# A change to a kernel

A Trainium2 kernel in raw Bass. Each change is traced through the code before it is run; then its result is given, and at the end why.

## The inputs

From the reference program:

~~~python
D_MODEL = 2048
BATCH = 1
SEQ = 256
DEPTH = 2
CHUNK = 64
RET_WIDTH = D_MODEL // 2
RET_HEADS = 4
RET_HEAD_DIM = RET_WIDTH // RET_HEADS
ROPE_BASE = 10000.0
RET_GN_EPS = 1e-5
RWKV_WIDTH = D_MODEL - RET_WIDTH
RWKV_HEAD_DIM = 64
RWKV_HEADS = RWKV_WIDTH // RWKV_HEAD_DIM
RWKV_LN_EPS = 64e-5
DECAY_RANK = _rwkv_lora_rank(1.8, 0.5)
ICLR_RANK = _rwkv_lora_rank(1.8, 0.5)
VRES_RANK = _rwkv_lora_rank(1.3, 0.5)
GATE_RANK = _rwkv_lora_rank(0.6, 0.8)
RET_IN = 4 * RET_WIDTH
RWKV_IN = 3 * RWKV_WIDTH + DECAY_RANK + ICLR_RANK + GATE_RANK
EVEN_IN = RET_IN + RWKV_IN
LRU_WIDTH = D_MODEL
LRU_BLOCK = 256
LRU_BLOCKS = LRU_WIDTH // LRU_BLOCK
CONV_WIDTH = 4
LRU_C = 8.0
D_FF = 4 * D_MODEL
NORM_EPS = 1e-6
N_EVEN = (DEPTH + 1) // 2
N_ODD = DEPTH // 2
kernel_name = 'hybrid_retention_rwkv7_rglru_trunk'
~~~

The reference program's inputs, by name, type and shape:

~~~text
x: float32 [1, 256, 2048]
ev_norm: float32 [1, 2048]
ev_w_in: float32 [1, 2048, 7456]
ev_w_out: float32 [1, 2048, 2048]
rw_mu: float32 [1, 3360]
rw_w0: float32 [1, 1024]
rw_w2: float32 [1, 64, 1024]
rw_a0: float32 [1, 1024]
rw_a2: float32 [1, 64, 1024]
rw_g2: float32 [1, 160, 1024]
rw_k_k: float32 [1, 1024]
rw_k_a: float32 [1, 1024]
rw_r_k: float32 [1, 16, 64]
rw_lnx_w: float32 [1, 1024]
rw_lnx_b: float32 [1, 1024]
rw_v0: float32 [0, 1024]
rw_v1: float32 [0, 1024, 32]
rw_v2: float32 [0, 32, 1024]
od_norm: float32 [1, 2048]
od_w_in: float32 [1, 2048, 4096]
od_conv_w: float32 [1, 4, 2048]
od_conv_b: float32 [1, 2048]
od_gx_w: float32 [1, 8, 256, 256]
od_gx_b: float32 [1, 2048]
od_ga_w: float32 [1, 8, 256, 256]
od_ga_b: float32 [1, 2048]
od_lam: float32 [1, 2048]
od_w_out: float32 [1, 2048, 2048]
ff_norm: float32 [2, 2048]
ff_w1: float32 [2, 2048, 8192]
ff_w2: float32 [2, 8192, 2048]
final_norm: float32 [2048]
~~~

## The kernel

This version passes the check below. Parts that the changes do not touch are left out, as marked.

~~~python
from contextlib import ExitStack
import concourse.bass as bass
from concourse import mybir
ALU = mybir.AluOpType
ACT = mybir.ActivationFunctionType
AX_X = mybir.AxisListType.X
F32 = mybir.dt.float32
F32R = mybir.dt.float32r
P = 128
T = 256
HALVES = T // P
D = 2048
KT = D // P
WIDE = 512
# ... lines 15 to 17 left out
CHUNK = 64
NCHUNK = T // CHUNK
RET_W = 1024
RET_HEADS = 4
RW_BLOCKS = 8
LEVELS = 6
# ... lines 24 to 30 left out
RW_EPS = 64e-5
DECAY_C = 0.6065306597126334
# ... lines 33 to 40 left out
CIDENT, CONES, CLEVEL, CSTRICT, CINCL, CSEG = 0, 128, 256, 256 + 128 * LEVELS, 384 + 128 * LEVELS, 448 + 128 * LEVELS
NCONST = CSEG + 256
def trunk(nc, x_in, params, consts, cossin, rdecay, ev_w_in, ev_w_out, rw_w2, rw_a2, rw_g2, od_w_in, gx_w, ga_w,
          od_w_out, ff_w1, ff_w2, final_norm, out):
    ctx = ExitStack()
    with ctx:
        def sb(name, shape, dt=F32, scope=ctx):
            return scope.enter_context(nc.sbuf_tensor(name, shape, dt))
        sems = {}
        def sem(name):
            if name not in sems:
                sems[name] = ctx.enter_context(nc.semaphore(name))
            return sems[name]
# ... lines 54 to 76 left out
        con = lasting("con", [P, NCONST])
# ... lines 78 to 80 left out
        stg = lasting("stg", [P, 2, HALVES, WIDE])
# ... lines 82 to 88 left out
        hidB_hi, hidB_lo = (at_b(n, [P, KT // 2, T], F32R) for n in ("hidB_hi", "hidB_lo"))
# ... lines 90 to 92 left out
        rw = Region(early.at)
        lora_in = rw("lora_in", [P, 4, T])
        lora_w = rw("lora_w", [P, 3, P])
        half_bias = rw("half_bias", [P, 2, RW_BLOCKS])
        def diagonal(name):
            return rw(name, [P, NCHUNK, P])
        v_bd, beta_bd, key_bd, kappa_bd = (diagonal(n) for n in ("v_bd", "beta_bd", "key_bd", "kappa_bd"))
        v_tok, key_tok, beta_tok = (diagonal(n) for n in ("v_tok", "key_tok", "beta_tok"))
        level_a, inv_t, seen_v = (diagonal(n) for n in ("level_a", "inv_t", "seen_v"))
        seen_y = rw("seen_y", [P, 2, NCHUNK, CHUNK])
# ... lines 103 to 108 stand in the diff
        table_d = rt("table_d", [P, 2, HALVES, T])
        table_cs = rt("table_cs", [P, HALVES, 2, P])
        rot_q, rot_k = (rt(n, [P, 4, HALVES, P]) for n in ("rot_q", "rot_k"))
# ... lines 112 to 122 left out
        acc = [ctx.enter_context(nc.psum_tensor(f"acc{i}", [P, WIDE], F32)) for i in range(4)]
        tp = [ctx.enter_context(nc.psum_tensor(f"tp{i}", [P, WIDE], F32)) for i in range(4)]
        def pcol(name, k):
            return par[:, COLS[name][0] + k:COLS[name][0] + k + 1]
        def xT(kt):
# ... lines 128 to 132 left out
        hi_ready, lo_ready, unit_used = sem("hi_ready"), sem("lo_ready"), sem("unit_used")
        t_done = [sem("t_done0"), sem("t_done1")]
        x_landed, x_updated, ssq_done = sem("x_landed"), sem("x_updated"), sem("ssq_done")
        stg_written, squared, t_hi, lhs_ready, z_ready = (sem("stg_written"), sem("squared"), sem("t_hi"),
# ... lines 137 to 145 left out
        def split_hi(act, n, j, wide=WIDE):
            act.wait_ge(raw_landed[j % RING], 16 * (2 * n + j // RING + 1))
            wait_count(act, unit_used, 8 * n + j - RING + 1)
            act.activation(w_hi[:, j % RING, :, 0:wide], raw[:, j % RING, :, 0:wide], ACT.Copy).then_inc(hi_ready, 1)
        def split_lo(dve, n, j, wide=WIDE):
            dve.wait_ge(hi_ready, 8 * n + j + 1)
            dve.tensor_tensor(w_lo[:, j % RING, :, 0:wide], raw[:, j % RING, :, 0:wide],
                              w_hi[:, j % RING, :, 0:wide], ALU.subtract).then_inc(lo_ready, 1)
        def multiply_part(pe, n, part, lhs, bank, wide=WIDE):
            j, kt, h = part // 4, part // 2, part % 2
            if part % 4 == 0:
                pe.wait_ge(lo_ready, 8 * n + j + 1)
            hi, lo = lhs(kt)
            o, tok = acc[2 * bank + h][:, 0:wide], slice(h * P, (h + 1) * P)
            wh, wl = w_hi[:, j % RING, kt % KU, 0:wide], w_lo[:, j % RING, kt % KU, 0:wide]
            nc.tensor.matmul(o, hi[:, tok], wh, start=(kt == 0), stop=False)
            nc.tensor.matmul(o, hi[:, tok], wl, start=False, stop=False)
            last = nc.tensor.matmul(o, lo[:, tok], wh, start=False, stop=(kt == KT - 1))
            if part % 4 == 3:
                last.then_inc(unit_used, 1)
# ... lines 166 to 294 left out
        def dve_finish_norm(dve, g):
            if g["post"] == "x" and g["col"] == 3 * WIDE and g.get("summed", True):
                dve.wait_ge(std_ready, g["norm"])
                dve.reciprocal(rstd[:, :], rstd[:, :]).then_inc(rstd_ready, 1)
# ... lines 299 to 325 left out
        def residual(c, k, gain, q=0, last=True):
            return dict(n=c["n"] + k, bank=k % 2, post="x", col=k * WIDE, transposed=last and gain is not None, gain=gain,
                        summed=last, wide=WIDE, tused=c["tused"][k % 2] + k // 2, xu=c["xu"] + k, xs=c["xs"] + k,
                        thi=c["thi"] + 4 * k, lhs=c["lhs"] + 4 * k, tp=(lhs_ready, c["lhs"] + 4 * max(k - 1, 0)),
                        norm=c["norm"] + 1)
        def mlp_group(c, q, g, gain):
            n, lhs0 = c["n"] + 8 * q, c["lhs"] + 8 * q
            if g < 4:
                free = (x_updated, c["xu"] + 4 * (q - 1) + g + 3) if g < 2 else (stg_written, 2 * (c["stg"] + 4 * q + g - 1))
                return dict(n=n + g, bank=g % 2, post="square", g=g, wide=WIDE, free=free, need=(c["lhs"] - 4, c["lhs"]),
                            tused=c["tused"][g % 2] + 2 * q + g // 2, stg=c["stg"] + 4 * q + g, hid=c["hid"] + 4 * q + g,
                            thi=c["thi"] + 8 * q + 2 * g, lhs=lhs0 + 2 * g, tp=(lhs_ready, lhs0 + 2 * max(g - 1, 0)),
                            norm=c["norm"])
# ... lines 339 to 345 left out
        def mlp(role, eng, layer, c, prev, gain):
            w1, w2 = ff_w1[layer], ff_w2[layer]
            def part(q, g, prev):
# ... lines 349 to 357 left out
            for g in range(1, 8):
                part(QUARTERS - 1, g, mlp_group(c, QUARTERS - 1, g - 1, gain))
            return mlp_group(c, QUARTERS - 1, 7, gain)
        def after_mlp(c, gain):
            t = 4 if gain else 0
            return dict(n=c["n"] + 32, tused=[v + 8 + t // 2 for v in c["tused"]], stg=c["stg"] + 16, hid=c["hid"] + 16,
                        xu=c["xu"] + 16, xs=c["xs"] + 4, thi=c["thi"] + 32 + 4 * t, lhs=c["lhs"] + 32 + 4 * t,
                        norm=c["norm"] + 1)
# ... lines 366 to 374 stand in the diff
            return dve.tensor_copy(z_lora[0:32, 2, :], bank[0:32, 0:T])
        LORA = dict(n=0, bank=0, post="z", wide=LORA_W, free=None, need=(12, 16), tused=2, stg=0, norm=1,
# ... lines 377 to 393 left out
        RET_N, RET_STG = 7, 7
        def once(eng, name, count):
            eng.wait_ge(sem(name), count)
        class Own:
            def __init__(self, eng, name, it=0, per=0):
                self.eng, self.sem, self.base, self.per, self.k = eng, sem(name), it * per, per, 0
            def __call__(self, ins):
                self.k += 1
                ins.then_inc(self.sem, 1)
                self.eng.wait_ge(self.sem, self.base + self.k)
# ... lines 404 to 415 stand in the diff
        def rwkv_zero(dve):
            for t in (v_bd, beta_bd, key_bd, kappa_bd):
                dve.memset(t[:, :, :], 0.0).then_inc(sem("rw_zeroed"), 1)
            for t in (lora_in[64:128, 0, :], lora_in[0:64, 1, :], lora_in[32:64, 3, :], lora_in[64:128, 3, :],
# ... lines 420 to 432 stand in the diff
                dve.tensor_scalar(half_bias[:, i, :], par[:, c0:c0 + RW_BLOCKS], 0.5, None, ALU.mult)\
                   .then_inc(sem("half_bias_ready"), 1)
            once(dve, "z_ready", 14)
# ... lines 436 to 460 stand in the diff
                else:
# ... lines 462 to 507 stand in the diff
                              ALU.mult).then_inc(sem("seen_ready"), 1)
# ... lines 509 to 533 stand in the diff
                    dve.scalar_tensor_tensor(new, tp[0][:, 0:P], end, scaled[:, :], ALU.mult, ALU.add)\
# ... lines 535 to 653 stand in the diff
                mm(tp[2][:, c * P:(c + 1) * P], key_bd[:, c, :], kappa_bd[:, c, :])
                mm(tp[3][:, c * CHUNK:(c + 1) * CHUNK], beta_bd[:, c, :], rho)
                last = mm(tp[3][:, T + c * CHUNK:T + (c + 1) * CHUNK], key_bd[:, c, :], rho)
            last.then_inc(sem("products_done"), 1)
            pe.wait_ge(sem("tokens_ready"), 3 * p + 1)
# ... lines 659 to 683 stand in the diff
                for c in range(NCHUNK):
                    last = mm(tp[1][:, c * P:(c + 1) * P], key_bd[:, c, :], beta_bd[:, c, :])
                last.then_inc(sem("inv_t_done"), 1)
                if l < LEVELS - 1:
# ... lines 688 to 693 stand in the diff
                s, v = state[:, c % 2, :], v_tok[:, c, :]
                if c:
# ... lines 696 to 705 stand in the diff
                    mm(tp[0][:, 0:P], beta_tok[:, c, :], u_bd[:, :], first=False).then_inc(sem("state_done"), 1)
                y = tp[1][:, c * CHUNK:(c + 1) * CHUNK]
                if c:
                    mm(y, s, chunks(rho_t)[:, c, :], last=False)
# ... lines 710 to 745 stand in the diff
            return ret_tok[:, group, :, c0:c1] if half is None else ret_tok[:, group, half, c0:c1]
        def rotate(eng, kind, rot, name):
            cos, sin = table_cs[:, :, 0, :], table_cs[:, :, 1, :]
            products, done = sem(name + "_products"), sem(name + "_rotated")
            for h in range(RET_HEADS):
                t1, t2 = ret_view(kind, h, part=0), ret_view(kind, h, part=1)
                if h:
                    eng.wait_ge(done, 2 * h)
# ... lines 754 to 756 left out
                eng.tensor_tensor(t1, rot[:, 0, :, :], rot[:, 1, :, :], ALU.subtract).then_inc(done, 1)
                eng.tensor_tensor(t2, rot[:, 2, :, :], rot[:, 3, :, :], ALU.add).then_inc(done, 1)
        RET_DONE = 2 * (RET_STG + 8)
        def retention(role, eng):
# ... lines 761 to 772 left out
            elif role == "dve":
# ... lines 774 to 776 left out
                for s in range(RET_HEADS + 2):
# ... lines 778 to 785 left out
                    if 0 <= h < RET_HEADS:
# ... lines 787 to 792 left out
                        eng.tensor_scalar(rdev[:, :], rmean[:, :, 1], RET_EPS, None, ALU.add).then_inc(sem("ret_variance"), 1)
# ... lines 794 to 802 left out
                    if h >= 0:
                        once(eng, "ret_hi", h + 1)
                        eng.tensor_tensor(hidA_lo[:, 2 * h:2 * h + 2, :],
                                          tp[2 * (h % 2)][:, :].rearrange("p (c t) -> p c t", c=2),
                                          hidA_hi[:, 2 * h:2 * h + 2, :], ALU.subtract).then_inc(sem("ret_split"), 1)
# ... lines 808 to 873 left out
        def out_projection(role, eng, c, w, gain, free, tp_first, need, prev=None):
# ... lines 875 to 889 left out
        C_ODD = after_mlp(C_MLP0, "od_norm")
# ... lines 891 to 1085 left out
        block = ctx.enter_context(nc.Block())
# ... lines 1087 to 1133 left out
    cols = [np.eye(P), same]
# ... lines 1135 to 1150 left out
    decay = np.where(seen[None], np.exp(lg[:, None, None] * np.abs(n - m)[None]), 0.0) / 16.0
# ... lines 1152 to 1180 left out
~~~

## The check

Each version is built for the chip and then run in the instruction-level simulator with its race detector on. The run must end, and the outputs must be finite and agree with the reference within bounds. A version can fail by a data race, a semaphore race, a deadlock, NaN or inf, wrong values, a read of memory that it has not written, or a refusal by the build. The simulator fills memory that was never written with NaN and refuses most reads of bytes that still belong to an earlier tile.

## Change 1, to the kernel above

~~~diff
--- before.py
+++ after.py
@@ -103,6 +103,7 @@
         state = rw("state", [P, 2, P])
         scaled, rhs_u, u_bd = (rw(n, [P, P]) for n in ("scaled", "rhs_u", "u_bd"))
         decay = rw("decay", [P, NCHUNK, CHUNK + 1])
+        decay_end = rw("decay_end", [P, NCHUNK])
         extra = rw("extra", [P, 4, T])
         rt = Region(early.at)
         qT, kT = rt("qT", [P, 8, T]), rt("kT", [P, 8, T])
@@ -366,9 +367,9 @@
         z_lora = extra
         def tile(t, i):
             return t[:, i // 4, (i // 2) % 2, (i % 2) * T:(i % 2 + 1) * T]
-        k_t, r_t, v_t, kk_t, b_t, km_t, sq_t, nrm_t = (tile(stg, i) for i in range(8))
+        out_t, cen_t, csq_t, kk_t, b_t, km_t, sq_t, nrm_t = (tile(stg, i) for i in range(8))
         rho_t, em_t = junk[:, 0:T], junk[:, T:2 * T]
-        thw_t, sum_t, iclr_t, outg_t = (extra[:, i, :] for i in range(4))
+        thw_t, sum_t, iclr_t, bon_t = (extra[:, i, :] for i in range(4))
         def lora_move(dve, c, bank):
             if c == 0:
                 return dve.tensor_copy(z_lora[:, 0:2, :], bank[:, :].rearrange("p (c t) -> p c t", c=2))
@@ -404,12 +405,17 @@
             def end(self):
                 assert not self.per or self.k == self.per, self.k
         HEADS = ((slice(0, 64), slice(0, 64)), (slice(64, 128), slice(64, 128)))
+        R_BLOCK, K_BLOCK, V_BLOCK = 0, RW_BLOCKS, 2 * RW_BLOCKS
         def chunks(t):
             return t.rearrange("p (c t) -> p c t", c=NCHUNK)
+        def in_chunks(t):
+            return t.rearrange("p (c n) -> p c n", c=NCHUNK)
         def over_chunks(col, wide=P):
             return con[:, col:col + wide].rearrange("p (o n) -> p o n", o=1).broadcast_to((P, NCHUNK, wide))
         def pcol_at(name, p):
             return par[:, bass.ds(p + COLS[name][0], 1)]
+        def z_at(p, block):
+            return z[:, bass.ds(p + block, 1), :].rearrange("p o t -> p (o t)")
         def mix_difference(dve, own, dst, src, rows=P):
             dve.tensor_tensor(dst[0:rows, 1:T], src[0:rows, 0:T - 1], src[0:rows, 1:T], ALU.subtract).then_inc(own, 1)
             dve.tensor_scalar(dst[0:rows, 0:1], src[0:rows, 0:1], -1.0, None, ALU.mult).then_inc(own, 1)
@@ -420,13 +426,14 @@
                       lora_w[32:64, 2, :], lora_w[64:128, 2, :]):
                 dve.memset(t, 0.0).then_inc(sem("rw_zeroed"), 1)
             dve.memset(decay[:, :, 0:1], 1.0).then_inc(sem("rw_zeroed"), 1)
-        def load_lora(pool, p):
-            landed = sem("lora_landed")
+        def load_front_lora(pool, p):
             cols = bass.ds(p * P, P)
-            pool.dma_start(lora_w[0:64, 0, :], rw_w2[:, cols]).then_inc(landed, 16)
-            pool.dma_start(lora_w[64:128, 0, :], rw_a2[:, cols]).then_inc(landed, 16)
-            pool.dma_start(lora_w[:, 1, :], rw_g2[0:P, cols]).then_inc(landed, 16)
-            pool.dma_start(lora_w[0:32, 2, :], rw_g2[P:P + 32, cols]).then_inc(landed, 16)
+            pool.dma_start(lora_w[0:64, 0, :], rw_w2[:, cols]).then_inc(sem("front_lora_landed"), 16)
+            pool.dma_start(lora_w[64:128, 0, :], rw_a2[:, cols]).then_inc(sem("front_lora_landed"), 16)
+        def load_gate_lora(pool, p):
+            cols = bass.ds(p * P, P)
+            pool.dma_start(lora_w[:, 1, :], rw_g2[0:P, cols]).then_inc(sem("gate_lora_landed"), 16)
+            pool.dma_start(lora_w[0:32, 2, :], rw_g2[P:P + 32, cols]).then_inc(sem("gate_lora_landed"), 16)
         def rwkv_prepare_dve(dve):
             for i, name in enumerate(("w0", "a0")):
                 c0 = COLS[name][0]
@@ -436,25 +443,142 @@
             rows = (P, P, 32)
             for i, (dst, n) in enumerate(zip((kk_t, b_t, km_t), rows)):
                 mix_difference(dve, sem("lora_difference"), dst, z_lora[:, i, :], n)
-            for i, (dst, dif, n) in enumerate(zip((k_t, r_t, v_t), (kk_t, b_t, km_t), rows)):
+            for i, (dst, dif, n) in enumerate(zip((out_t, cen_t, csq_t), (kk_t, b_t, km_t), rows)):
                 once(dve, "lora_difference", 2 * i + 2)
                 mu = par[0:n, COLS["mu"][0] + 24 + i:COLS["mu"][0] + 25 + i]
                 dve.scalar_tensor_tensor(dst[0:n], dif[0:n], mu, z_lora[0:n, i, :], ALU.mult, ALU.add)\
                    .then_inc(sem("lora_mixed"), 1)
-            once(dve, "lora_inputs", 4)
         def rwkv_prepare_act(act):
             once(act, "rw_zeroed", 11)
             once(act, "lora_mixed", 3)
             done = sem("lora_inputs")
-            act.activation(lora_in[0:64, 0, :], k_t[0:64], ACT.Tanh).then_inc(done, 1)
-            act.activation(lora_in[64:128, 1, :], k_t[64:128], ACT.Copy).then_inc(done, 1)
-            act.activation(lora_in[:, 2, :], r_t, ACT.Sigmoid).then_inc(done, 1)
-            act.activation(lora_in[0:32, 3, :], v_t[0:32], ACT.Sigmoid).then_inc(done, 1)
+            act.activation(lora_in[0:64, 0, :], out_t[0:64], ACT.Tanh).then_inc(done, 1)
+            act.activation(lora_in[64:128, 1, :], out_t[64:128], ACT.Copy).then_inc(done, 1)
+            act.activation(lora_in[:, 2, :], cen_t, ACT.Sigmoid).then_inc(done, 1)
+            act.activation(lora_in[0:32, 3, :], csq_t[0:32], ACT.Sigmoid).then_inc(done, 1)
             once(act, "half_bias_ready", 2)
-        def rwkv_pool(pool, p, load):
-            if load:
-                pool.wait_ge(sem("lora_done"), p + 1)
-                load_lora(pool, p + 1)
+        def dve_front_mix(dve, q):
+            if not isinstance(q, int) or q:
+                dve.wait_ge(sem("kappa_ready"), 7 * q)
+                dve.wait_ge(sem("bonus_in"), q)
+            else:
+                once(dve, "lora_mixed", 3)
+            dif = sem("difference")
+            for t, block in ((kk_t, K_BLOCK), (b_t, R_BLOCK), (km_t, V_BLOCK)):
+                mix_difference(dve, dif, t, z_at(q, block))
+            for i, (t, block) in enumerate(((kk_t, K_BLOCK), (b_t, R_BLOCK), (km_t, V_BLOCK))):
+                dve.wait_ge(dif, 6 * q + 2 * i + 2)
+                dve.scalar_tensor_tensor(z_at(q, block), t, pcol_at("mu", q + block), z_at(q, block), ALU.mult, ALU.add)\
+                   .then_inc(sem("mixed"), 1)
+        def dve_front_decay(dve, own, q):
+            dve.wait_ge(sem("tanh_ready"), 2 * q + 1)
+            own(dve.tensor_scalar(thw_t, thw_t, 1.0, None, ALU.add))
+            dve.tensor_tensor_scan(sum_t, con[:, CSEG:CSEG + T], thw_t, 0.0, ALU.mult, ALU.add)\
+               .then_inc(sem("log_decay_ready"), 1)
+            dve.wait_ge(sem("tanh_ready"), 2 * q + 2)
+            own(dve.tensor_scalar(iclr_t, iclr_t, 0.5, 0.5, ALU.mult, ALU.add))
+            dve.wait_ge(sem("mixed"), 3 * q + 3)
+            own(dve.tensor_scalar(km_t, iclr_t, -1.0, pcol_at("k_a", q), ALU.add, ALU.mult))
+            own(dve.scalar_tensor_tensor(km_t, km_t, 1.0, z_at(q, K_BLOCK), ALU.add, ALU.mult))
+        def dve_front_sum(dve, q):
+            dve.wait_ge(sem("kk_sum_done"), q + 1)
+            dve.tensor_scalar(nrm_t, acc[0][:, 0:T], 1e-24, None, ALU.max).then_inc(sem("kk_sum_read"), 1)
+        def dve_front_kk(dve, own, q):
+            dve.wait_ge(sem("kk_root_ready"), q + 1)
+            own(dve.reciprocal(nrm_t, nrm_t))
+            own(dve.scalar_tensor_tensor(kk_t, z_at(q, K_BLOCK), pcol_at("k_k", q), nrm_t, ALU.mult, ALU.mult))
+            own(dve.tensor_tensor(b_t, kk_t, iclr_t, ALU.mult))
+            own.end()
+        def dve_front_keys(dve, q):
+            dve.wait_ge(sem("decay_ready"), 2 * q + 2)
+            for a, b in HEADS:
+                dve.tensor_tensor(beta_bd[a, :, b], chunks(b_t[a]), chunks(em_t[a]), ALU.mult).then_inc(sem("kappa_ready"), 1)
+            for a, b in HEADS:
+                dve.tensor_tensor(key_bd[a, :, b], chunks(km_t[a]), chunks(em_t[a]), ALU.mult).then_inc(sem("kappa_ready"), 1)
+            dve.scalar_tensor_tensor(sq_t, z_at(q, R_BLOCK), pcol_at("r_k", q), km_t, ALU.mult, ALU.mult)\
+               .then_inc(sem("bonus_in"), 1)
+        def dve_front_kappa(dve, q):
+            for a, b in HEADS:
+                dve.tensor_tensor(kappa_bd[a, :, b], chunks(kk_t[a]), decay[a, :, 0:CHUNK], ALU.mult).then_inc(sem("kappa_ready"), 1)
+        def dve_front_rho(dve, q):
+            dve.tensor_tensor(chunks(rho_t), chunks(z_at(q, R_BLOCK)), decay[:, :, 1:CHUNK + 1], ALU.mult)\
+               .then_inc(sem("kappa_ready"), 1)
+        def act_front_square(act, q):
+            act.wait_ge(sem("mixed"), 3 * q + 3)
+            act.activation(b_t, z_at(q, K_BLOCK), ACT.Square, scale=pcol_at("k_k", q)).then_inc(sem("kk_square"), 1)
+        def act_front_tanh(act, q):
+            act.wait_ge(sem("lora_done"), q + 1)
+            act.activation(thw_t, acc[1][:, 0:T], ACT.Tanh, scale=0.5,
+                           bias=half_bias[:, 0, bass.ds(q, 1)]).then_inc(sem("tanh_ready"), 1)
+            act.activation(iclr_t, acc[1][:, T:2 * T], ACT.Tanh, scale=0.5,
+                           bias=half_bias[:, 1, bass.ds(q, 1)]).then_inc(sem("tanh_ready"), 1)
+        def act_front_exp(act, q):
+            act.wait_ge(sem("log_decay_ready"), q + 1)
+            act.activation(decay[:, :, 1:CHUNK + 1], chunks(sum_t), ACT.Exp, scale=-DECAY_C / 2).then_inc(sem("decay_ready"), 1)
+            act.activation(em_t, sum_t, ACT.Exp, scale=DECAY_C / 2).then_inc(sem("decay_ready"), 1)
+        def act_front_root(act, q):
+            act.wait_ge(sem("kk_sum_read"), q + 1)
+            act.activation(nrm_t, nrm_t, ACT.Sqrt).then_inc(sem("kk_root_ready"), 1)
+        def act_front_v(act, q):
+            for a, b in HEADS:
+                act.activation(v_bd[a, :, b], chunks(z_at(q, V_BLOCK)[a]), ACT.Copy).then_inc(sem("v_ready"), 1)
+        def mm(out, lhsT, rhs, first=True, last=True):
+            return nc.tensor.matmul(out, lhsT, rhs, start=first, stop=last)
+        ones = con[:, CONES:CONES + P]
+        def pe_front_lora(pe, q):
+            pe.wait_ge(sem("front_lora_landed"), 32 * (q + 1))
+            if not isinstance(q, int) or q:
+                pe.wait_ge(sem("tanh_ready"), 2 * q)
+            mm(acc[1][:, 0:T], lora_w[:, 0, :], lora_in[:, 0, :])
+            mm(acc[1][:, T:2 * T], lora_w[:, 0, :], lora_in[:, 1, :]).then_inc(sem("lora_done"), 1)
+        def pe_front_sum(pe, q):
+            if not isinstance(q, int) or q > 1:
+                pe.wait_ge(sem("gated"), q - 1)
+            pe.wait_ge(sem("kk_square"), q + 1)
+            mm(acc[0][:, 0:T], ones, b_t).then_inc(sem("kk_sum_done"), 1)
+        def pe_mean(pe, n):
+            pe.wait_ge(sem("bonus_ready"), n + 1)
+            pe.wait_ge(sem("out_copied"), n + 1)
+            mm(acc[0][:, 0:T], ones, out_t).then_inc(sem("mean_done"), 1)
+        def pe_variance(pe, n):
+            pe.wait_ge(sem("gate_lora_landed"), 32 * (n + 1))
+            pe.wait_ge(sem("centred_square"), n + 1)
+            mm(acc[0][:, 0:T], ones, csq_t)
+            mm(acc[0][:, T:2 * T], lora_w[:, 1, :], lora_in[:, 2, :], last=False)
+            mm(acc[0][:, T:2 * T], lora_w[:, 2, :], lora_in[:, 3, :], first=False).then_inc(sem("variance_done"), 1)
+        def dve_centre(dve, n):
+            if not isinstance(n, int) or n:
+                dve.wait_ge(sem("rw_split"), n)
+            dve.wait_ge(sem("mean_done"), n + 1)
+            dve.scalar_tensor_tensor(cen_t, acc[0][:, 0:T], -1.0 / CHUNK, out_t, ALU.mult, ALU.add).then_inc(sem("centred"), 1)
+        def act_centre_square(act, n):
+            act.wait_ge(sem("centred"), n + 1)
+            act.activation(csq_t, cen_t, ACT.Square).then_inc(sem("centred_square"), 1)
+        def dve_variance(dve, n):
+            dve.wait_ge(sem("variance_done"), n + 1)
+            dve.tensor_scalar(csq_t, acc[0][:, 0:T], 1.0 / CHUNK, RW_EPS, ALU.mult, ALU.add).then_inc(sem("variance_ready"), 1)
+        def act_deviation(act, n):
+            act.wait_ge(sem("variance_ready"), n + 1)
+            act.activation(csq_t, csq_t, ACT.Sqrt).then_inc(sem("deviation_ready"), 1)
+        def dve_gate(dve, n):
+            own = Own(dve, "norm_own", n, 4)
+            dve.wait_ge(sem("deviation_ready"), n + 1)
+            own(dve.reciprocal(csq_t, csq_t))
+            own(dve.tensor_tensor(cen_t, cen_t, csq_t, ALU.mult))
+            own(dve.tensor_scalar(cen_t, cen_t, pcol_at("lnx_w", n), pcol_at("lnx_b", n), ALU.mult, ALU.add))
+            dve.wait_ge(sem("bonus_ready"), n + 1)
+            own(dve.tensor_tensor(cen_t, cen_t, bon_t, ALU.add))
+            dve.tensor_tensor(cen_t, cen_t, acc[0][:, T:2 * T], ALU.mult).then_inc(sem("gated"), 1)
+            own.end()
+        def act_result_hi(act, n):
+            act.wait_ge(sem("gated"), n + 1)
+            act.activation(hidB_hi[:, bass.ds(n, 1), :].rearrange("p o t -> p (o t)"), cen_t, ACT.Copy).then_inc(sem("rw_hi"), 1)
+        def dve_result_lo(dve, n):
+            dve.wait_ge(sem("rw_hi"), n + 1)
+            dve.tensor_tensor(hidB_lo[:, bass.ds(n, 1), :].rearrange("p o t -> p (o t)"), cen_t,
+                              hidB_hi[:, bass.ds(n, 1), :].rearrange("p o t -> p (o t)"), ALU.subtract)\
+               .then_inc(sem("rw_split"), 1)
+        def rwkv_pool(pool, p, gate, front):
             for l in range(1, LEVELS):
                 if l == 1:
                     pool.wait_ge(sem("inv_start"), p + 1)
@@ -462,46 +586,25 @@
                     pool.wait_ge(sem("y_done"), 5 * p + l - 1)
                 pool.tensor_tensor(level_a[:, :, :], v_bd[:, :, :], over_chunks(CLEVEL + l * P), ALU.mult)\
                     .then_inc(sem("level_ready"), 1)
-        def rwkv_dve(dve, p):
-            n = RET_N + p
-            own = Own(dve, "dve_own", p, 13)
-            split_lo(dve, n, 0)
-            dif = sem("difference")
-            for i, (dst, blk) in enumerate(((kk_t, 8), (b_t, 0), (km_t, 16))):
-                mix_difference(dve, dif, dst, z[:, bass.ds(p + blk, 1), :].rearrange("p o t -> p (o t)"))
-            for i, (dst, d, blk) in enumerate(((k_t, kk_t, 8), (r_t, b_t, 0), (v_t, km_t, 16))):
-                dve.wait_ge(dif, 6 * p + 2 * i + 2)
-                dve.scalar_tensor_tensor(dst, d, pcol_at("mu", p + blk), z[:, bass.ds(p + blk, 1), :]
-                                         .rearrange("p o t -> p (o t)"), ALU.mult, ALU.add).then_inc(sem("mixed"), 1)
-            split_lo(dve, n, 1)
-            dve.wait_ge(sem("kk_sum_done"), p + 1)
-            dve.tensor_scalar(nrm_t, tp[0][:, 0:T], 1e-24, None, ALU.max).then_inc(sem("kk_sum_read"), 1)
-            dve.wait_ge(sem("tanh_ready"), 2 * p + 1)
-            own(dve.tensor_scalar(thw_t, thw_t, 1.0, None, ALU.add))
-            dve.tensor_tensor_scan(sum_t, con[:, CSEG:CSEG + T], thw_t, 0.0, ALU.mult, ALU.add)\
-               .then_inc(sem("log_decay_ready"), 1)
-            dve.wait_ge(sem("tanh_ready"), 2 * p + 2)
-            own(dve.tensor_scalar(iclr_t, iclr_t, 0.5, 0.5, ALU.mult, ALU.add))
-            own(dve.tensor_scalar(km_t, iclr_t, -1.0, pcol_at("k_a", p), ALU.add, ALU.mult))
-            own(dve.scalar_tensor_tensor(km_t, km_t, 1.0, k_t, ALU.add, ALU.mult))
-            dve.wait_ge(sem("kk_root_ready"), p + 1)
-            own(dve.reciprocal(nrm_t, nrm_t))
-            own(dve.scalar_tensor_tensor(kk_t, k_t, pcol_at("k_k", p), nrm_t, ALU.mult, ALU.mult))
-            own(dve.tensor_tensor(b_t, kk_t, iclr_t, ALU.mult))
-            split_lo(dve, n, 2)
-            dve.wait_ge(sem("decay_ready"), 2 * p + 2)
-            for a, b in HEADS:
-                dve.tensor_tensor(kappa_bd[a, :, b], chunks(kk_t[a]), decay[a, :, 0:CHUNK], ALU.mult).then_inc(sem("kappa_ready"), 1)
-            dve.tensor_tensor(chunks(rho_t), chunks(r_t), decay[:, :, 1:CHUNK + 1], ALU.mult).then_inc(sem("kappa_ready"), 1)
-            for a, b in HEADS:
-                dve.tensor_tensor(beta_bd[a, :, b], chunks(b_t[a]), chunks(em_t[a]), ALU.mult).then_inc(sem("kappa_ready"), 1)
-            for a, b in HEADS:
-                dve.tensor_tensor(key_bd[a, :, b], chunks(km_t[a]), chunks(em_t[a]), ALU.mult).then_inc(sem("kappa_ready"), 1)
-            dve.scalar_tensor_tensor(sq_t, r_t, pcol_at("r_k", p), km_t, ALU.mult, ALU.mult).then_inc(sem("bonus_in"), 1)
-            split_lo(dve, n, 3)
+                if l == 2 and gate:
+                    pool.wait_ge(sem("variance_done"), p)
+                    load_gate_lora(pool, p)
+                if l == 4 and front:
+                    pool.wait_ge(sem("lora_done"), p + 2)
+                    load_front_lora(pool, p + 2)
+        def rwkv_dve(dve, p, norm, front):
+            g, q = RET_N + p, p + 1
+            own = Own(dve, "dve_own", p, 4)
+            front_own = Own(dve, "front_own", q, 7)
+            if norm:
+                dve_centre(dve, p - 1)
+                dve.wait_ge(sem("state_ready"), 3 * p)
+            own(dve.tensor_copy(decay_end[:, :], decay[:, :, CHUNK]))
+            if front:
+                dve_front_mix(dve, q)
             dve.wait_ge(sem("products_done"), p + 1)
-            dve.tensor_tensor(seen_v[:, :, :], tp[2][:, :].rearrange("p (c n) -> p c n", c=NCHUNK), over_chunks(CSTRICT),
-                              ALU.mult).then_inc(sem("seen_ready"), 1)
+            dve.tensor_tensor(seen_v[:, :, :], in_chunks(tp[2][:, :]), over_chunks(CSTRICT), ALU.mult)\
+               .then_inc(sem("seen_ready"), 1)
             dve.scalar_tensor_tensor(seen_y[:, 0, :, :], chunks(tp[3][:, 0:T]), -1.0, over_chunks(CINCL, CHUNK),
                                      ALU.mult, ALU.mult).then_inc(sem("seen_ready"), 1)
             dve.tensor_tensor(seen_y[:, 1, :, :], chunks(tp[3][:, T:2 * T]), over_chunks(CINCL, CHUNK),
@@ -509,25 +612,42 @@
             dve.wait_ge(sem("a_copied"), p + 1)
             own(dve.tensor_tensor(level_a[:, :, :], v_bd[:, :, :], over_chunks(CLEVEL), ALU.mult))
             dve.wait_ge(sem("tokens_done"), 3 * p + 2)
-            own(dve.tensor_tensor(key_bd[:, :, :], over_chunks(CIDENT), level_a[:, :, :], ALU.subtract))
-            dve.sem_inc(sem("inv_start"), 1)
-            split_lo(dve, n, 4)
+            dve.tensor_tensor(key_bd[:, :, :], over_chunks(CIDENT), level_a[:, :, :], ALU.subtract).then_inc(sem("inv_start"), 1)
+            split_lo(dve, g, 2)
+            if norm:
+                dve_variance(dve, p - 1)
             for l in range(1, LEVELS):
                 dve.wait_ge(sem("y_done"), 5 * p + l)
                 if l == 1:
                     dve.wait_ge(sem("tokens_done"), 3 * p + 3)
-                dve.tensor_tensor(beta_bd[:, :, :], over_chunks(CIDENT), tp[2][:, :].rearrange("p (c n) -> p c n", c=NCHUNK),
-                                  ALU.subtract).then_inc(sem("w_ready"), 1)
+                dve.tensor_tensor(beta_bd[:, :, :], over_chunks(CIDENT), in_chunks(tp[2][:, :]), ALU.subtract)\
+                   .then_inc(sem("w_ready"), 1)
                 if l < LEVELS - 1:
                     dve.wait_ge(sem("inv_done"), 4 * p + l)
-                    dve.tensor_copy(key_bd[:, :, :], tp[0][:, :].rearrange("p (c n) -> p c n", c=NCHUNK))\
-                       .then_inc(sem("inv_ready"), 1)
+                    dve.tensor_copy(key_bd[:, :, :], in_chunks(tp[0][:, :])).then_inc(sem("inv_ready"), 1)
+                if l == 1:
+                    split_lo(dve, g, 3)
+                    if norm:
+                        dve_gate(dve, p - 1)
                 if l == 2:
-                    split_lo(dve, n, 5)
-            split_lo(dve, n, 6)
+                    if front:
+                        dve_front_decay(dve, front_own, q)
+                if l == 3:
+                    if norm:
+                        dve_result_lo(dve, p - 1)
+                    if front:
+                        dve_front_sum(dve, q)
+                    split_lo(dve, g, 4)
+                if l == 4:
+                    split_lo(dve, g, 5)
+                    if front:
+                        dve_front_kk(dve, front_own, q)
             for c in range(NCHUNK - 1):
+                if c == 0:
+                    dve.wait_ge(sem("bonus_done"), p + 1)
+                    dve.tensor_tensor(bon_t, acc[0][:, 0:T], z_at(p, V_BLOCK), ALU.mult).then_inc(sem("bonus_ready"), 1)
                 dve.wait_ge(sem("state_done"), 3 * p + c + 1)
-                new, end = state[:, (c + 1) % 2, :], decay[:, c, CHUNK:CHUNK + 1]
+                new, end = state[:, (c + 1) % 2, :], decay_end[:, c:c + 1]
                 if c == 0:
                     dve.tensor_scalar(new, tp[0][:, 0:P], end, None, ALU.mult).then_inc(sem("state_ready"), 1)
                 else:
@@ -535,119 +655,88 @@
                        .then_inc(sem("state_ready"), 1)
                 if c < NCHUNK - 2:
                     dve.wait_ge(sem("state_ready"), 3 * p + c + 1)
-                    own(dve.tensor_scalar(scaled[:, :], new, decay[:, c + 1, CHUNK:CHUNK + 1], None, ALU.mult))
-                if c == 1:
-                    split_lo(dve, n, 7)
-            dve.wait_ge(sem("mean_done"), p + 1)
-            dve.scalar_tensor_tensor(b_t, tp[2][:, 0:T], -1.0 / CHUNK, kk_t, ALU.mult, ALU.add).then_inc(sem("centred"), 1)
-            dve.wait_ge(sem("bonus_done"), p + 1)
-            dve.tensor_tensor(km_t, tp[0][:, 0:T], v_t, ALU.mult).then_inc(sem("bonus_ready"), 1)
-            dve.wait_ge(sem("variance_done"), p + 1)
-            dve.tensor_scalar(nrm_t, tp[3][:, 0:T], 1.0 / CHUNK, RW_EPS, ALU.mult, ALU.add).then_inc(sem("variance_ready"), 1)
-            dve.wait_ge(sem("deviation_ready"), p + 1)
-            own(dve.reciprocal(nrm_t, nrm_t))
-            own(dve.tensor_tensor(b_t, b_t, nrm_t, ALU.mult))
-            dve.tensor_scalar(b_t, b_t, pcol_at("lnx_w", p), pcol_at("lnx_b", p), ALU.mult, ALU.add).then_inc(sem("normed"), 1)
-            dve.wait_ge(sem("normed"), 2 * p + 1)
-            dve.wait_ge(sem("bonus_ready"), p + 1)
-            dve.tensor_tensor(b_t, b_t, km_t, ALU.add).then_inc(sem("normed"), 1)
-            dve.wait_ge(sem("normed"), 2 * p + 2)
-            dve.tensor_tensor(b_t, b_t, outg_t, ALU.mult).then_inc(sem("gated"), 1)
-            dve.wait_ge(sem("rw_hi"), p + 1)
-            dve.tensor_tensor(hidB_lo[:, bass.ds(p, 1), :].rearrange("p o t -> p (o t)"), b_t,
-                              hidB_hi[:, bass.ds(p, 1), :].rearrange("p o t -> p (o t)"), ALU.subtract)\
-               .then_inc(sem("rw_split"), 1)
-            dve.wait_ge(sem("rw_split"), p + 1)
+                    own(dve.tensor_scalar(scaled[:, :], new, decay_end[:, c + 1:c + 2], None, ALU.mult))
+                    split_lo(dve, g, 6 + c)
+            if front:
+                dve.wait_ge(sem("inv_t_done"), LEVELS * (p + 1))
+                dve_front_keys(dve, q)
+                split_lo(dve, g + 1, 0)
+                dve.wait_ge(sem("rhs_done"), NCHUNK * (p + 1))
+                dve_front_kappa(dve, q)
+                dve.wait_ge(sem("out_done"), p + 1)
+                dve_front_rho(dve, q)
+                split_lo(dve, g + 1, 1)
             own.end()
-        def rwkv_act(act, p):
-            n = RET_N + p
-            split_hi(act, n, 0)
-            split_hi(act, n, 1)
-            act.wait_ge(sem("mixed"), 3 * p + 1)
-            act.activation(sq_t, k_t, ACT.Square, scale=pcol_at("k_k", p)).then_inc(sem("kk_square"), 1)
-            act.wait_ge(sem("mixed"), 3 * p + 3)
-            for a, b in HEADS:
-                act.activation(v_bd[a, :, b], chunks(v_t[a]), ACT.Copy).then_inc(sem("v_ready"), 1)
-            act.wait_ge(sem("kk_sum_read"), p + 1)
-            act.activation(nrm_t, nrm_t, ACT.Sqrt).then_inc(sem("kk_root_ready"), 1)
-            act.wait_ge(sem("lora_done"), p + 1)
-            act.activation(thw_t, tp[1][:, 0:T], ACT.Tanh, scale=0.5,
-                           bias=half_bias[:, 0, bass.ds(p, 1)]).then_inc(sem("tanh_ready"), 1)
-            act.activation(iclr_t, tp[2][:, 0:T], ACT.Tanh, scale=0.5,
-                           bias=half_bias[:, 1, bass.ds(p, 1)]).then_inc(sem("tanh_ready"), 1)
-            act.activation(outg_t, tp[3][:, 0:T], ACT.Copy).then_inc(sem("gate_ready"), 1)
-            split_hi(act, n, 2)
+        def rwkv_act(act, p, norm, front):
+            g, q = RET_N + p, p + 1
             act.wait_ge(sem("tokens_done"), 3 * p + 1)
-            act.activation(v_tok[:, :, :], tp[0][:, :].rearrange("p (c n) -> p c n", c=NCHUNK), ACT.Copy)\
-               .then_inc(sem("tokens_ready"), 1)
-            act.wait_ge(sem("log_decay_ready"), p + 1)
-            act.activation(decay[:, :, 1:CHUNK + 1], chunks(sum_t), ACT.Exp, scale=-DECAY_C / 2).then_inc(sem("decay_ready"), 1)
-            act.activation(em_t, sum_t, ACT.Exp, scale=DECAY_C / 2).then_inc(sem("decay_ready"), 1)
-            split_hi(act, n, 3)
+            act.activation(v_tok[:, :, :], in_chunks(tp[0][:, :]), ACT.Copy).then_inc(sem("tokens_ready"), 1)
+            if norm:
+                act_centre_square(act, p - 1)
+            split_hi(act, g, 2)
             act.wait_ge(sem("products_done"), p + 1)
-            act.activation(v_bd[:, :, :], tp[1][:, :].rearrange("p (c n) -> p c n", c=NCHUNK), ACT.Copy)\
-               .then_inc(sem("a_copied"), 1)
+            act.activation(v_bd[:, :, :], in_chunks(tp[1][:, :]), ACT.Copy).then_inc(sem("a_copied"), 1)
             act.wait_ge(sem("tokens_done"), 3 * p + 2)
-            act.activation(key_tok[:, :, :], tp[0][:, :].rearrange("p (c n) -> p c n", c=NCHUNK), ACT.Copy)\
-               .then_inc(sem("tokens_ready"), 1)
+            act.activation(key_tok[:, :, :], in_chunks(tp[0][:, :]), ACT.Copy).then_inc(sem("tokens_ready"), 1)
+            if front:
+                act_front_square(act, q)
             act.wait_ge(sem("tokens_done"), 3 * p + 3)
-            act.activation(beta_tok[:, :, :], tp[3][:, :].rearrange("p (c n) -> p c n", c=NCHUNK), ACT.Copy, scale=-1.0)\
-               .then_inc(sem("tokens_ready"), 1)
-            split_hi(act, n, 4)
+            act.activation(beta_tok[:, :, :], in_chunks(tp[3][:, :]), ACT.Copy, scale=-1.0).then_inc(sem("tokens_ready"), 1)
             for l in range(LEVELS):
                 act.wait_ge(sem("inv_t_done"), LEVELS * p + l + 1)
-                act.activation(inv_t[:, :, :], tp[1][:, :].rearrange("p (c n) -> p c n", c=NCHUNK), ACT.Copy)\
-                   .then_inc(sem("inv_t_ready"), 1)
+                act.activation(inv_t[:, :, :], in_chunks(tp[1][:, :]), ACT.Copy).then_inc(sem("inv_t_ready"), 1)
+                if l == 0:
+                    split_hi(act, g, 3)
+                    if norm:
+                        act_deviation(act, p - 1)
+                if l == 1:
+                    if front:
+                        act_front_tanh(act, q)
                 if l == 2:
-                    split_hi(act, n, 5)
-            split_hi(act, n, 6)
+                    if norm:
+                        act_result_hi(act, p - 1)
+                    split_hi(act, g, 4)
+                if l == 3:
+                    if front:
+                        act_front_exp(act, q)
+                        act_front_root(act, q)
+                if l == 4:
+                    split_hi(act, g, 5)
+            if front:
+                act.wait_ge(sem("level_ready"), 5 * (p + 1))
+                act_front_v(act, q)
             for c in range(NCHUNK):
                 act.wait_ge(sem("rhs_done"), NCHUNK * p + c + 1)
                 act.activation(rhs_u[:, :], tp[2][:, 0:P], ACT.Copy).then_inc(sem("rhs_ready"), 1)
                 act.wait_ge(sem("u_done"), NCHUNK * p + c + 1)
                 act.activation(u_bd[:, :], tp[3][:, 0:P], ACT.Copy).then_inc(sem("u_ready"), 1)
-                if c == 1:
-                    split_hi(act, n, 7)
+                if c < 2:
+                    split_hi(act, g, 6 + c)
+                elif c == 2 and front:
+                    split_hi(act, g + 1, 0)
             act.wait_ge(sem("out_done"), p + 1)
-            act.activation(kk_t, tp[1][:, 0:T], ACT.Copy).then_inc(sem("out_copied"), 1)
-            act.wait_ge(sem("centred"), p + 1)
-            act.activation(em_t, b_t, ACT.Square).then_inc(sem("centred_square"), 1)
-            act.wait_ge(sem("variance_ready"), p + 1)
-            act.activation(nrm_t, nrm_t, ACT.Sqrt).then_inc(sem("deviation_ready"), 1)
-            act.wait_ge(sem("gated"), p + 1)
-            act.activation(hidB_hi[:, bass.ds(p, 1), :].rearrange("p o t -> p (o t)"), b_t, ACT.Copy).then_inc(sem("rw_hi"), 1)
-            act.wait_ge(unit_used, 8 * (n + 1))
+            act.activation(out_t, tp[1][:, 0:T], ACT.Copy).then_inc(sem("out_copied"), 1)
+            act.wait_ge(unit_used, 8 * (g + 1))
             for h in range(HALVES):
                 act.activation(ret_tok[:, bass.ds(p, 1), h, :].rearrange("p o n -> p (o n)"), acc[2 + h][:, :], ACT.Copy,
                                scale=rstd[:, h:h + 1]).then_inc(stg_written, 1)
-        def rwkv_pe(pe, p):
-            n = RET_N + p
-            done_parts = [0]
-            def more(m):
-                for part in range(done_parts[0], done_parts[0] + m):
-                    multiply_part(pe, n, part, xT, 1)
-                done_parts[0] += m
-            def mm(out, lhsT, rhs, first=True, last=True):
-                return nc.tensor.matmul(out, lhsT, rhs, start=first, stop=last)
-            ones = con[:, CONES:CONES + P]
-            pe.wait_ge(stg_written, 2 * (RET_STG + p))
-            more(2)
-            pe.wait_ge(sem("kk_square"), p + 1)
-            mm(tp[0][:, 0:T], ones, sq_t).then_inc(sem("kk_sum_done"), 1)
-            pe.wait_ge(sem("lora_landed"), 64 * (p + 1))
-            mm(tp[1][:, 0:T], lora_w[:, 0, :], lora_in[:, 0, :])
-            mm(tp[2][:, 0:T], lora_w[:, 0, :], lora_in[:, 1, :])
-            mm(tp[3][:, 0:T], lora_w[:, 1, :], lora_in[:, 2, :], last=False)
-            mm(tp[3][:, 0:T], lora_w[:, 2, :], lora_in[:, 3, :], first=False).then_inc(sem("lora_done"), 1)
-            more(2)
+            if front:
+                split_hi(act, g + 1, 1)
+        def more(pe, p, parts, m):
+            due = min(32, parts[0] + m)
+            for part in range(parts[1], due):
+                multiply_part(pe, RET_N + p, part, xT, 1)
+            parts[:] = due, max(due, parts[1])
+        def rwkv_pe(pe, p, norm, front, parts):
             pe.wait_ge(sem("v_ready"), 2 * p + 2)
-            pe.wait_ge(sem("kk_sum_read"), p + 1)
             for c in range(NCHUNK):
                 last = nc.tensor.transpose(tp[0][:, c * P:(c + 1) * P], v_bd[:, c, :], ident)
             last.then_inc(sem("tokens_done"), 1)
-            more(3)
+            if norm:
+                pe_mean(pe, p - 1)
+            pe.wait_ge(stg_written, 2 * (RET_STG + p))
+            more(pe, p, parts, 3)
             pe.wait_ge(sem("kappa_ready"), 7 * p + 7)
-            pe.wait_ge(sem("gate_ready"), p + 1)
             for c in range(NCHUNK):
                 rho = chunks(rho_t)[:, c, :]
                 mm(tp[1][:, c * P:(c + 1) * P], kappa_bd[:, c, :], beta_bd[:, c, :])
@@ -659,25 +748,29 @@
             for c in range(NCHUNK):
                 last = nc.tensor.transpose(tp[0][:, c * P:(c + 1) * P], key_bd[:, c, :], ident)
             last.then_inc(sem("tokens_done"), 1)
-            more(2)
+            if norm:
+                pe_variance(pe, p - 1)
+            more(pe, p, parts, 2)
             pe.wait_ge(sem("seen_ready"), 3 * p + 3)
             for c in range(NCHUNK):
                 last = nc.tensor.transpose(tp[3][:, c * P:(c + 1) * P], beta_bd[:, c, :], ident)
             last.then_inc(sem("tokens_done"), 1)
-            more(1)
+            more(pe, p, parts, 2)
             pe.wait_ge(sem("inv_start"), p + 1)
             for c in range(NCHUNK):
                 last = nc.tensor.transpose(tp[1][:, c * P:(c + 1) * P], key_bd[:, c, :], ident)
             last.then_inc(sem("inv_t_done"), 1)
+            if front:
+                pe_front_lora(pe, p + 1)
             pe.wait_ge(sem("tokens_ready"), 3 * p + 2)
             for l in range(1, LEVELS):
-                more(1)
+                more(pe, p, parts, 1)
                 pe.wait_ge(sem("level_ready"), 5 * p + l)
                 pe.wait_ge(sem("inv_t_ready"), LEVELS * p + l)
                 for c in range(NCHUNK):
                     last = mm(tp[2][:, c * P:(c + 1) * P], level_a[:, c, :], inv_t[:, c, :])
                 last.then_inc(sem("y_done"), 1)
-                more(1)
+                more(pe, p, parts, 2)
                 pe.wait_ge(sem("w_ready"), 5 * p + l)
                 if l > 1:
                     pe.wait_ge(sem("inv_ready"), 4 * p + l - 1)
@@ -688,6 +781,8 @@
                     for c in range(NCHUNK):
                         last = mm(tp[0][:, c * P:(c + 1) * P], beta_bd[:, c, :], key_bd[:, c, :])
                     last.then_inc(sem("inv_done"), 1)
+                if l == 2 and front:
+                    pe_front_sum(pe, p + 1)
             pe.wait_ge(sem("tokens_ready"), 3 * p + 3)
             pe.wait_ge(sem("inv_t_ready"), LEVELS * (p + 1))
             for c in range(NCHUNK):
@@ -696,10 +791,16 @@
                     pe.wait_ge(sem("state_ready"), 3 * p + c)
                     mm(tp[2][:, 0:P], kappa_bd[:, c, :], s, last=False)
                 mm(tp[2][:, 0:P], seen_v[:, c, :], v, first=(c == 0)).then_inc(sem("rhs_done"), 1)
-                more(1)
+                if c == 0:
+                    if front:
+                        pe.wait_ge(sem("kk_sum_read"), p + 2)
+                    else:
+                        pe.wait_ge(sem("gated"), p)
+                    mm(acc[0][:, 0:T], ones, sq_t).then_inc(sem("bonus_done"), 1)
+                more(pe, p, parts, 1)
                 pe.wait_ge(sem("rhs_ready"), NCHUNK * p + c + 1)
                 mm(tp[3][:, 0:P], inv_t[:, c, :], rhs_u[:, :]).then_inc(sem("u_done"), 1)
-                more(1)
+                more(pe, p, parts, 1)
                 pe.wait_ge(sem("u_ready"), NCHUNK * p + c + 1)
                 if c < NCHUNK - 1:
                     mm(tp[0][:, 0:P], key_tok[:, c, :], v, last=False)
@@ -710,36 +811,75 @@
                 mm(y, v, seen_y[:, 1, c, :], first=(c == 0), last=False)
                 last = mm(y, u_bd[:, :], seen_y[:, 0, c, :], first=False)
             last.then_inc(sem("out_done"), 1)
-            mm(tp[0][:, 0:T], ones, sq_t).then_inc(sem("bonus_done"), 1)
-            more(2)
-            pe.wait_ge(sem("out_copied"), p + 1)
-            mm(tp[2][:, 0:T], ones, kk_t).then_inc(sem("mean_done"), 1)
-            more(32 - done_parts[0])
-            pe.wait_ge(sem("centred_square"), p + 1)
-            mm(tp[3][:, 0:T], ones, em_t).then_inc(sem("variance_done"), 1)
+            more(pe, p, parts, 32)
         def rwkv(role, eng):
+            LAST = RW_BLOCKS - 1
             if role == "sp":
                 with eng.Fori(0, RW_BLOCKS) as p:
                     for j in range(UNITS):
                         load_unit(eng, RET_N + p, j, ev_w_in, 0, p * WIDE)
             elif role == "pool":
                 once(eng, "rw_zeroed", 11)
-                load_lora(eng, 0)
-                with eng.Fori(0, RW_BLOCKS - 1) as p:
-                    rwkv_pool(eng, p, True)
-                rwkv_pool(eng, RW_BLOCKS - 1, False)
+                load_front_lora(eng, 0)
+                load_gate_lora(eng, 0)
+                once(eng, "lora_done", 1)
+                load_front_lora(eng, 1)
+                rwkv_pool(eng, 0, False, True)
+                with eng.Fori(1, LAST - 1) as p:
+                    rwkv_pool(eng, p, True, True)
+                for p in (LAST - 1, LAST):
+                    rwkv_pool(eng, p, True, False)
             elif role == "dve":
+                for j in range(2):
+                    split_lo(eng, RET_N, j)
                 rwkv_prepare_dve(eng)
-                with eng.Fori(0, RW_BLOCKS) as p:
-                    rwkv_dve(eng, p)
+                dve_front_mix(eng, 0)
+                own = Own(eng, "front_own", 0, 7)
+                dve_front_sum(eng, 0)
+                dve_front_decay(eng, own, 0)
+                dve_front_kk(eng, own, 0)
+                dve_front_keys(eng, 0)
+                dve_front_kappa(eng, 0)
+                dve_front_rho(eng, 0)
+                rwkv_dve(eng, 0, False, True)
+                with eng.Fori(1, LAST) as p:
+                    rwkv_dve(eng, p, True, True)
+                rwkv_dve(eng, LAST, True, False)
+                dve_centre(eng, LAST)
+                dve_variance(eng, LAST)
+                dve_gate(eng, LAST)
+                dve_result_lo(eng, LAST)
             elif role == "act":
+                for j in range(2):
+                    split_hi(eng, RET_N, j)
                 rwkv_prepare_act(eng)
-                with eng.Fori(0, RW_BLOCKS) as p:
-                    rwkv_act(eng, p)
+                act_front_square(eng, 0)
+                act_front_v(eng, 0)
+                act_front_tanh(eng, 0)
+                act_front_exp(eng, 0)
+                act_front_root(eng, 0)
+                rwkv_act(eng, 0, False, True)
+                with eng.Fori(1, LAST) as p:
+                    rwkv_act(eng, p, True, True)
+                rwkv_act(eng, LAST, True, False)
+                act_centre_square(eng, LAST)
+                act_deviation(eng, LAST)
+                act_result_hi(eng, LAST)
             elif role == "pe":
+                parts = [0, 0]
+                eng.wait_ge(stg_written, 2 * RET_STG)
+                more(eng, 0, parts, 4)
                 eng.wait_ge(sem("lora_inputs"), 4)
-                with eng.Fori(0, RW_BLOCKS) as p:
-                    rwkv_pe(eng, p)
+                pe_front_sum(eng, 0)
+                pe_front_lora(eng, 0)
+                more(eng, 0, parts, 4)
+                parts[0] = 0
+                rwkv_pe(eng, 0, False, True, parts)
+                with eng.Fori(1, LAST) as p:
+                    rwkv_pe(eng, p, True, True, [0, 0])
+                rwkv_pe(eng, LAST, True, False, [0, 0])
+                pe_mean(eng, LAST)
+                pe_variance(eng, LAST)
         def ret_view(kind, h, half=None, part=None):
             group, c0 = 2 * kind + h // 2, (h % 2) * 2 * P + (part or 0) * P
             c1 = c0 + (2 * P if part is None else P)
~~~

### Trace

1. Hunks in order.
- `decay_end`: 16 bytes per partition in region `rw`; `extra` moves up.
- Tile names: `out_t, cen_t, csq_t` replace `k_t, r_t, v_t` in `stg`; `bon_t` replaces `outg_t` in `extra`.
- Helpers `in_chunks`, `z_at`; the LoRA load splits into `front_lora_landed` and `gate_lora_landed`.
- `rwkv_prepare_*`: new names; the DVE's `lora_inputs` wait goes.
- New front functions (block q=p+1) and norm functions (n=p-1), using `acc[0]`, `acc[1]`.
- `rwkv_pool`, `rwkv_dve`, `rwkv_act`, `rwkv_pe` rebuilt with `norm`/`front` flags; `inv_start` moves onto the instruction.
- `rwkv`: prologue, block 0, `Fori(1, LAST)`, block 7, epilogue.

2. Removed `once(dve, "lora_inputs", 4)`: who now orders the DVE's partial writes of `kappa_bd` after its memsets? `dve_front_keys` waits `decay_ready` 2, and the ACT gives that after `once(act, "rw_zeroed", 11)`. The lora sources `out_t, cen_t, csq_t` are next written in block 0's tail and in norm 0, after PE's `lora_inputs` 4. Closed.

3. Own counts. `dve_own` per 4: `decay_end` copy, `level_a`, two `scaled` (c=0,1). `front_own` per 7: four in decay, three in kk; bases 0, 7, ..., 49. `norm_own` per 4: reciprocal, multiply, affine, add. All agree with `end()`.

4. In-place mix of `z_at(q, block)`. Differences read z first; each write waits `difference` 6q+2i+2, the second increment of that pair. Reuse of `kk_t, b_t, km_t` waits `kappa_ready` 7q and `bonus_in` q. One front gives 2+2+2+1=7 and 1, so at q=1 the values are 7 and 1. Later readers use the mixed z, including `bon_t` for block p. Sound.

5. `b_t` passes between engines: the DVE difference, then ACT's square after `mixed` 3q+3, PE's `kk_sum`, then the DVE's kk product after `kk_root_ready`. That root follows `kk_sum_read`, which follows `kk_sum_done`. Ordered.

6. Is `decay` overwritten early? ACT's exp for q waits `log_decay_ready` q+1; the scan comes after the `decay_end` copy, whose Own wait completes. The copy waits `state_ready` 3p before overwriting the last block's `decay_end`, and the state updates now read only `decay_end`. `em_t` is read by `keys` of q-1, covered by `kappa_ready` 7q.

7. `acc[0]`, middle trip p=3. `pe_mean(2)` waits `bonus_ready` 3 and `out_copied` 3; the DVE reads, giving `centred` 3; ACT squares. `pe_variance(2)` waits `centred_square` 3. The DVE reads the left half for the variance and the right half in the gate, giving `gated` 3. `pe_front_sum(4)` waits `gated` q-1=3; `kk_sum_read` 5 lets the bonus in (p+2=5); `bonus_ready` 4 lets the next mean in. At p=7 the bonus waits `gated` 7 from n=6. At p=0, q=1 has no gated wait, but `kk_square` 2 comes after `act_front_root(0)`, which waited `kk_sum_read` 1. No PE write meets a read.

8. The gate product starts with `first_mm` in the bank's right half. The Trainium skill's PSUM page says this clears the whole bank's bits, not its data. The variance in the left half is already complete, and the second gate matmul finds its own columns set. Values hold.

9. `acc[1]`: `pe_front_lora(q)` waits `tanh_ready` 2q, so both reads of q-1 are done. Its weights: loads 0 and 1 in the pool prologue, then q=p+2 for p=0..5, reaching 7, each after `lora_done` p+2. The wait is 32(q+1). Gate weights: block 0 at start, blocks 1..7 at l==2 after `variance_done` p; the final wait 256 is 8 loads of 32. No later load enters before the wait that counts it.

10. Diagonal buffers. `beta_bd` and `key_bd` are rewritten after `inv_t_done` 6(p+1), the last level's PE reads. `kappa_bd` waits `rhs_done` 4(p+1), `rho_t` waits `out_done` p+1, and `v_bd` waits `level_ready` 5(p+1). `sq_t` is rewritten after `bonus_done` p+1. The off-diagonal blocks stay zero because products of block-diagonal tiles are block-diagonal.

11. `tp` banks across blocks. `tp[0]`: PE waited `state_ready` 3p+3 at c=3, so the DVE's read is done before the next transposes. `tp[1]`: ACT's `out_t` copy is covered by `pe_mean`'s `out_copied`, ahead of the products. `tp[2]` and `tp[3]`: `rhs_ready` and `u_ready` of c=3.

12. `inv_start` without Own: PE reads `key_bd` and Pool overwrites `level_a`, both after completion of the instruction that carries the increment. The DVE's own overwrite waits `inv_done`. Nothing is exposed.

13. Deadlock by parts. PE dues per block: 3, 5, 7; levels 8/10, 11/13, 14/16, 17/19, 20/22; chunks 24, 26, 28, 30; then 32. Unit 2 (part 8) is needed in l=1 after `y_done`; the DVE splits it before waiting on `y_done`. Unit 3 (part 12) in l=2 is split at the DVE's l==1, unit 4 (part 16) in l=4 at l==3, unit 5 (part 20) in l=5 at l==4. Unit 6 (part 24) at c=1 is split at c=0, unit 7 (part 28) at c=3 at c=1. ACT offers them at l=0,2,4 and c=0,1, each earlier.

14. Do cross waits cycle? The DVE's gate at l==1 needs `deviation_ready`, which ACT gives at l==0 after `variance_ready`. The DVE's decay at l==2 needs ACT's tanh at l==1, which needs `lora_done` from before the level loop. PE's `kk_sum` after l=2 needs `gated` from l==1. ACT's root at l==3 needs the DVE's l==3 sum, which needs PE's l=3 and, with `norm`, ACT's `rw_hi` from l==2. `split_lo(g+1, 0)` needs ACT's c==2. `unit_used` for it needs five units if the ring is four, as `16 * (2 * n + j // RING + 1)` suggests; PE has 20 parts by then. Clear.

15. Prologue: parts 0..7 run early, then `parts[0] = 0` with `parts[1]` 8, so block 0 skips them until due passes 8. Units 0 and 1 are split before. For later blocks ACT and DVE split (g+1,0) and (g+1,1) at the tail. `hi_ready` order is kept on both engines.

16. Epilogue: `gated` 8, `rw_hi` 8, `rw_split` 8. Retention overlays `rw` and may use `acc[0]`; its first waits are left out. ACT and DVE enter it after all norm work; PE enters after `pe_variance(LAST)`. The unseen lines cannot be judged; the old DVE tail equally read `tp[0]`, `tp[2]` and `tp[3]` up to the variance.

17. Operands: each DVE instruction takes at most one PSUM input, Pool only SBUF, and the SBUF inputs start at the same partitions. Legal.

18. Weighing: no printed line yields a fault. The riskiest new access is the shared `acc[0]`, closed by `pe.wait_ge(sem("gated"), q - 1)` and the `kk_sum_read` p+2 wait. The residual risk is the unseen retention entry and region room. The forecast is that it passes.

Verdict before the run: it passes the check (chance of passing: 77 in 100).

### Result

The version passed the check.

## Why change 1 passed

A near version deadlocked:

~~~text
DeadlockException: Deadlock detected!
simulate(): machine quiescent with 43 timeline(s) still parked — deadlock:
  core 0 I-15560: parked on SemWait { wait: SyncWait { sync_type: semaphore, id: 105, ant_name: Some("lo_ready"), wait_mode: sem_ge_reg, wait_value: None, wait_reg: Some("SP_tmp_347") }, receive_overhead_ns: 0 }
  core 0 I-2063: parked on SemWait { wait: SyncWait { sync_type: semaphore, id: 133, ant_name: Some("lora_done"), wait_mode: sem_ge_imm, wait_value: Some(1), wait_reg: None }, receive_overhead_ns: 8 }
[cut]
~~~

From that version to this one (the hunks that bear on the fault; one other is left out):

~~~diff
--- before.py
+++ after.py
@@ -627,8 +627,8 @@
                     dve.tensor_copy(key_bd[:, :, :], in_chunks(tp[0][:, :])).then_inc(sem("inv_ready"), 1)
                 if l == 1:
+                    split_lo(dve, g, 3)
                     if norm:
                         dve_gate(dve, p - 1)
                 if l == 2:
-                    split_lo(dve, g, 3)
                     if front:
                         dve_front_decay(dve, front_own, q)
@@ -724,8 +724,8 @@
                 split_hi(act, g + 1, 1)
         def more(pe, p, parts, m):
-            todo = range(parts[0], min(32, parts[0] + m))
-            for part in todo:
+            due = min(32, parts[0] + m)
+            for part in range(parts[1], due):
                 multiply_part(pe, RET_N + p, part, xT, 1)
-            parts[0] += len(todo)
+            parts[:] = due, max(due, parts[1])
         def rwkv_pe(pe, p, norm, front, parts):
             pe.wait_ge(sem("v_ready"), 2 * p + 2)
@@ -831,10 +831,10 @@
                     rwkv_pool(eng, p, True, False)
             elif role == "dve":
+                for j in range(2):
+                    split_lo(eng, RET_N, j)
                 rwkv_prepare_dve(eng)
                 dve_front_mix(eng, 0)
                 own = Own(eng, "front_own", 0, 7)
                 dve_front_sum(eng, 0)
-                for j in range(2):
-                    split_lo(eng, RET_N, j)
                 dve_front_decay(eng, own, 0)
                 dve_front_kk(eng, own, 0)
@@ -867,5 +867,5 @@
                 act_result_hi(eng, LAST)
             elif role == "pe":
-                parts = [0]
+                parts = [0, 0]
                 eng.wait_ge(stg_written, 2 * RET_STG)
                 more(eng, 0, parts, 4)
@@ -874,8 +874,9 @@
                 pe_front_lora(eng, 0)
                 more(eng, 0, parts, 4)
+                parts[0] = 0
                 rwkv_pe(eng, 0, False, True, parts)
                 with eng.Fori(1, LAST) as p:
-                    rwkv_pe(eng, p, True, True, [0])
-                rwkv_pe(eng, LAST, True, False, [0])
+                    rwkv_pe(eng, p, True, True, [0, 0])
+                rwkv_pe(eng, LAST, True, False, [0, 0])
                 pe_mean(eng, LAST)
                 pe_variance(eng, LAST)
~~~

The easiest place to break was the prologue. PE's first `more(eng, 0, parts, 4)` reaches `pe.wait_ge(lo_ready, 8 * n + j + 1)` at part 0, ahead of `pe_front_sum(eng, 0)` and `pe_front_lora(eng, 0)`. The passing version puts `split_lo(eng, RET_N, j)` for units 0 and 1 first in the DVE branch.

The near version put it after `dve_front_sum(eng, 0)`, which waits `kk_sum_done` 1. PE gives that only after part 0, so PE waited for the DVE and the DVE for PE. The parked `lora_done` wait for 1 is downstream, likely Pool's or ACT's; the parked `lo_ready` wait uses an SP register, so it is likely SP's load loop.

Two more cycles stood behind it, not run alone. With one counter, block 0 resumed at part 8, which needs unit 2 before the products, while `split_lo(dve, g, 2)` follows `products_done`; `parts[1]` with `parts[0] = 0` removes that. In later blocks part 12 falls between `y_done` and `inv_done` of l=2, while the DVE split unit 3 only after that `inv_done`; it is now split at `l == 1`.

The rule is the code's: each engine runs its waits in program order.

On a chip. No chip run of this version is shown, and a pass in the simulator leaves that open.

The trace in hindsight. The forecast was right. Steps 13 and 15 decided it. Step 13's dues recount correctly: part 8 and part 12 fall in the second `more` of l=1 and l=2, part 16 in the first of l=4, part 20 in the second of l=5, and each split comes early enough. Step 15 names "Units 0 and 1 are split before" and the part 8 restart, but does not follow the cycle through `kk_sum_done` that the near version met. Step 14 inferred a ring of four, and step 16 left the retention entry open; the run settles both that entry and the region room for the simulator.

To carry over. When multiply parts are interleaved with other matmuls on PE, recount for each part which unit it needs, and check that the DVE's split of that unit precedes every DVE wait that PE meets only after that part, in the prologue as well as the loop.
